# A change to a kernel

A Trainium2 kernel in raw Bass. Each change is traced through the code before it is run; then its result is given, and at the end why.

## The inputs

From the reference program:

~~~python
D_MODEL = 1024
BATCH = 1
SEQ = 256
DEPTH = 2
GRID_W = 64
CTX_LEN = 256
N_EVEN = (DEPTH + 1) // 2
N_ODD = DEPTH // 2
EPS = 1e-6
A_CH = D_MODEL // 2
CONV_K = 31
B_CH = D_MODEL // 2
B_HEADS = 8
B_HD = B_CH // B_HEADS
CHUNK = 128
IN_E = 2 * A_CH + 2 * B_CH
QK_NOPE = 128
QK_ROPE = 64
V_HD = 128
MLA_HEADS = D_MODEL // V_HD
Q_RANK = 384
KV_RANK = 256
IN_O = Q_RANK + KV_RANK + QK_ROPE
ROPE_AXIS = QK_ROPE // 2
ROPE_FREQS = ROPE_AXIS // 2
ROPE_BASE = 10000.0
Q_BLOCK = 128
ATTN_SCALE = (QK_NOPE + QK_ROPE) ** -0.5
D_FF = 2816
N_EXPERTS = 8
TOP_K = 2
D_EXPERT = 3584
DEPTH_2 = 1
HEAD_DIM = 64
ATTN_SCALE_2 = HEAD_DIM ** -0.5
SWA_HEADS = 8
SWA_KV_HEADS = 2
SWA_WINDOW = 128
SWA_Q = SWA_HEADS * HEAD_DIM
SWA_KV = SWA_KV_HEADS * HEAD_DIM
SSM_WIDTH = 512
SSM_GROUP = 16
SSM_GROUPS = SSM_WIDTH // SSM_GROUP
SSM_STATE = 64
DT_MIN = 0.001
DT_MAX = 0.1
MOBA_HEADS = 8
MOBA_KV_HEADS = 2
MOBA_BLOCK = 256
MOBA_TOPK = 3
MOBA_Q_CHUNK = 64
MOBA_Q = MOBA_HEADS * HEAD_DIM
def setup_inputs(seed=0):
    out = dict(first_inputs(seed))
    for name, value in second_inputs(seed + 1).items():
        if name != "x":
            out[name + "_2"] = value
    return out
def setup_inputs(seed=0):
    import zlib
    import numpy as np
    out = dict(_drawn_inputs(seed))
    spreads = {}
    factors = {'e_conv_b': 8.0,
     'e_ln_a_g': 7.093,
     'e_ln_a_b': 7.167,
     'e_ln_v_g': 8.0,
     'e_ln_v_b': 8.0,
     'e_b_s': 8.0,
     'o_g_q': 8.0,
     'o_g_kv': 8.0,
     'norm_mix_2': 5.911,
     'sinks_2': 77.425,
     'lam_re_2': 64.0,
     'lam_im_2': 37.52,
     'log_step_2': 39.384,
     'b_re_2': 52.28,
     'b_im_2': 53.024,
     'c_re_2': 52.872,
     'c_im_2': 51.68,
     'norm_ffn_2': 8.721,
     'norm_final_2': 22.541}
    for name, (base, spread) in spreads.items():
        noise = np.random.default_rng([zlib.crc32(name.encode()), seed]).standard_normal(out[name].shape)
        drawn = base * np.exp(spread * noise) if base else spread * noise
        out[name] = __import__('jax').numpy.asarray(drawn.astype(out[name].dtype))
    for name, factor in factors.items():
        out[name] = (out[name] * factor).astype(out[name].dtype)
    return out
~~~

## The kernel

This version passes the check below. Parts that the changes do not touch are left out, as marked.

~~~python
from contextlib import ExitStack
import numpy as np
import concourse.bass as bass
from concourse import mybir
F32 = mybir.dt.float32
F32R = mybir.dt.float32r
I32 = mybir.dt.int32
ALU = mybir.AluOpType
ACT = mybir.ActivationFunctionType
AX = mybir.AxisListType.X
P = 128
D = 1024
T = 256
KT = D // P
DEPTH = 2
EPS = 1e-6
CONV_K = 31
PAD = CONV_K // 2
B_HEADS = 8
MLA_HEADS = 8
NOPE, ROPE, V_HD = 128, 64, 128
# ... lines 22 to 28 left out
LIGHT_CAP = 64
# ... lines 30 to 32 left out
PAIRS = 2
SLOT_PLACE = (0, 5, 1, 6, 2, 3, 4, 7)
HEAD = 64
SCALE2 = HEAD ** -0.5
# ... lines 37 to 42 stand in the diff
RING = 3
SLOT = 4096
N_ADA = 24
CH_OUT0 = N_ADA
CH_UP, CH_DOWN, CH_KV, CH_Q, CH_UKV, CH_UQ, CH_WO = 26, 37, 43, 44, 45, 46, 48
# ... lines 48 to 111 left out
def columns(sizes):
    at, out = 0, {}
# ... lines 114 to 117 left out
CONST_COLS, N_CONST = columns([("ident", P), ("tri", P), ("iota", P), ("iota8", 8), ("swa_dist", 384),
# ... lines 119 to 125 left out
NORMS = [(KT, 2, True), (KT, 2, True), (KT, 2, True), (2, 2, False), (3, 1, False), (KT, 1, True),
         (KT, 2, False), (KT, 1, False), (KT, 1, False)]
(N_MIX0, N_FFN0, N_MIX1, N_KV, N_Q, N_MOE, N_MIX2, N_FFN2, N_END2) = range(9)
NORM_BANK = {N_FFN0: 0}
FOLDED = {N_FFN0: (4, 1), N_MIX1: (4, 2), N_MOE: (KT - 1, 3), N_FFN2: (KT - 1, 4)}
def tiles_before(n):
    return sum(kt for kt, _, _ in NORMS[:n])
def modulated_before(n):
    return sum(kt for kt, _, mod in NORMS[:n] if mod)
X_MIX0, X_FFN0, X_MIX1, X_MOE, X_MIX2, X_FFN2 = (KT * i for i in range(1, 7))
PROJ = ([(C2_A, "dup", 0, ("ka", 0)), (C2_A, "dup", 64, ("ka", 1)), (C2_A, "tok", 128, ("va", 0)),
# ... lines 137 to 148 left out
def build(nc, A, out):
    with ExitStack() as ctx:
        def sb(name, *shape, dt=F32):
            return ctx.enter_context(nc.sbuf_tensor(name, list(shape), dt))
        def sem(name):
            return ctx.enter_context(nc.semaphore(name))
        s_small_in = sem("small_in")
# ... lines 156 to 184 left out
        s_h_ready = sem("h_ready")
# ... lines 186 to 222 left out
        s_lat_ready = sem("lat_ready")
        s_lat_sb = sem("lat_sb")
        s_rot_ready = sem("rot_ready")
        s_kpe_ready = sem("kpe_ready")
        s_kn_ready = sem("kn_ready")
        s_kn_sb = sem("kn_sb")
        s_v_ready = sem("v_ready")
        s_v_sb = sem("v_sb")
        s_q_ready = sem("q_ready")
        s_q_sb = sem("q_sb")
        s_qr_ready = sem("qr_ready")
        s_s_ready = sem("s_ready")
        s_m_ready = sem("m_ready")
        s_exp_ready = sem("exp_ready")
        s_p_ready = sem("p_ready")
        s_pt_ready = sem("pt_ready")
        s_pt_sb = sem("pt_sb")
        s_pv_ready = sem("pv_ready")
        s_o_sb = sem("o_sb")
        s_wo_ready = sem("wo_ready")
# ... lines 243 to 311 left out
        psum = ctx.enter_context(nc.psum_tensor("psum", [P, 8, 512], F32))
        def bank(b):
            return psum[:, b, :]
        def bank2(b):
            return psum[:, b, :].rearrange("p (s t) -> p s t", s=2)
        with nc.sbuf_tensor("ring", [P, RING, SLOT], F32) as ring:
            pass
        ring_r = sb("ring_r", P, RING, SLOT, dt=F32R)
        X = sb("X", P, 2, KT, T)
        with nc.sbuf_tensor("H", [P, 2, KT, T], F32) as H:
            pass
        H_lo = sb("H_lo", P, 2, KT, T, dt=F32R)
        const = sb("const", P, N_CONST)
# ... lines 325 to 334 left out
        def cn(name):
            a, b = CONST_COLS[name]
            return const[:, a:b]
# ... lines 338 to 340 left out
        ident = cn("ident")
# ... lines 342 to 350 left out
        with nc.sbuf_tensor("region", [P, REGION], F32) as region:
# ... lines 352 to 397 left out
        probs, probsT = reg(0, 3, 512), reg(1536, 3, 4, P)
        q_lat = reg(4096, 1, 3, T)
        kv_lat = reg(4864, 2, 2, T)
        k_pe = reg(5888, 2, T)
        q_n, q_r = reg(6400, KT, T), reg(8448, KT, T)
        k_n = reg(10496, KT, 2, T)
        v_tok = reg(14592, 4, D)
        o_T = reg(18688, KT, T)
        rot_t = reg(20736, KT, T)
# ... lines 407 to 455 left out
        row_max, neg_max, row_sum = sm(36, 4), sm(40, 4), sm(44, 4)
# ... lines 457 to 469 left out
        def slot(n, k=KT, width=None):
            v = ring[:, n % RING, :]
            width = width or SLOT // k
            return v[:, 0:k * width].rearrange("p (k n) -> p k n", k=k)
# ... lines 474 to 478 left out
            return out_unit(q, ring_r)
        def cols(w, c, n, rows=None):
            w = w if rows is None else w[rows[0]:rows[1], :]
# ... lines 482 to 488 stand in the diff
                sp.dma_start(dst, src).then_inc(w_in[n % RING], 16)
            def ada(n):
                s, r = divmod(n, ADA_PART)
                put_in(n, slot(n, 2), cols(A["w_ada"][s // 3], 2048 * (s % 3), 2048, (256 * r, 256 * r + 256)))
            for n in range(N_ADA):
                if n == ADA_FIRST:
                    sp.wait_ge(s_norm_sum, 1)
                    sp.dma_start(z_gate, cols(A["e_w_in"][0], 512, 512)).then_inc(s_gate_in, 16)
                    sp.dma_start(z_val, cols(A["e_w_in"][0], 0, 512)).then_inc(s_val_in, 16)
                    sp.dma_start(z_v, cols(A["e_w_in"][0], 1536, 512)).then_inc(s_v_in, 16)
                    sp.dma_start(mixer_ln, A["mixer"][:, 0:1024]).then_inc(s_mixer_in, 16)
                if n == N_ADA - 4:
                    sp.wait_ge(s_z_ready, 12)
                    sp.dma_start(mixer_heads, A["mixer"][:, 1024:2560]).then_inc(s_heads_in, 16)
                if n == ADA_FIRST + 8:
                    sp.wait_ge(s_z_ready, 7)
                    sp.dma_start(z_u, cols(A["e_w_in"][0], 1024, 512)).then_inc(s_u_in, 16)
# ... lines 506 to 524 left out
            for q in range(6):
# ... lines 526 to 532 left out
                put_in(n, slot(n, (r1 - r0) // P, 512), cols(A["e_ffn_w2"][0], 512 * (q // 3), 512, (r0, r1)))
            sp.wait_ge(s_ffn_lo, down_split(3))
            put_in(CH_KV, slot(CH_KV, KT, 320), cols(A["o_w_in"][0], Q_RANK, KV_RANK + ROPE))
            sp.wait_ge(s_ffn_lo, down_split(4))
            put_in(CH_Q, slot(CH_Q, KT, Q_RANK), cols(A["o_w_in"][0], 0, Q_RANK))
            sp.wait_ge(s_ffn_lo, down_split(5))
            put_in(CH_UKV, slot(CH_UKV, 2, 2048), cols(A["o_w_ukv"][0], 0, 2048))
            for q in range(2):
                sp.wait_ge(s_lat_ready, 3 * (q + 1))
                put_in(CH_UQ + q, slot(CH_UQ + q, 3, 768), cols(A["o_w_uq"][0], 768 * q, 768))
            sp.wait_ge(s_v_ready, 8)
            put_in(CH_WO, slot(CH_WO), cols(A["o_w_o"][0], 0, 512))
            sp.wait_ge(s_q_ready, 4)
            put_in(CH_WO + 1, slot(CH_WO + 1), cols(A["o_w_o"][0], 512, 512))
            def expert(e, it, first=False):
                for j in range(PER_EXPERT):
                    if first and j < RING:
                        sp.wait_ge(*((s_q_ready, MLA_HEADS), (s_wo_ready, 4), (s_wo_ready, 8))[j])
                    else:
                        sp.wait_ge(s_split_lo, QUARTERS * it + 4 * (j - RING + 1))
                    n = N_FIRST + j
                    if j < UPS:
                        block, mat, part = up_chunk(j)
                        w = A["o_exp_w3" if mat else "o_exp_w1"][0, e]
                        if j < WIDE_UPS:
                            put_in(n, slot(n, 4, UP_WIDE), cols(w, UP_WIDE * block, UP_WIDE, (512 * part, 512 * part + 512)))
                        else:
                            put_in(n, slot(n), cols(w, UP_WIDE * block, 512))
                    else:
                        d = j - UPS
                        put_in(n, slot(n, 4, D), A["o_exp_w2"][0, e, 512 * d:512 * d + 512, :].rearrange(
# ... lines 564 to 572 left out
            def put_in2(n, dst, src):
                sp.dma_start(dst, src).then_inc(w2_in[n % RING], 16)
# ... lines 575 to 600 left out
            sp.wait_ge(s_h_ready, tiles_before(N_END2) + KT)
            sp.dma_start(out, H[:, 0, :, :].rearrange("p k t -> p (k t)")).then_inc(s_out_stored, 16)
            sp.wait_ge(s_out_stored, 16)
        @block.tensor
        def _(pe):
            def group(dst, pairs, arriving=None):
                for i, (lhsT, rhs) in enumerate(pairs):
                    if arriving is not None:
                        pe.wait_ge(s_h_ready, tiles_before(arriving) + i + 1)
                    mm = pe.matmul(dst, lhsT, rhs, start=(i == 0), stop=(i == len(pairs) - 1))
                return mm
# ... lines 612 to 618 left out
            def norm(n, squares):
                kt, sets, _ = NORMS[n]
# ... lines 621 to 625 left out
                    pe.wait_ge(s_folded, count)
                for k in [0] + list(range(together, kt)):
                    pe.wait_ge(s_norm_sq, tiles_before(n) + k + 1)
                    mm = pe.matmul(bank(NORM_BANK.get(n, 7))[:, 0:w], ones[:, :], squares[:, k, 0:w], start=(k == 0), stop=(k == kt - 1))
# ... lines 630 to 636 stand in the diff
                s, r = divmod(c, ADA_PART)
                pe.wait_ge(w_in[c % RING], landed(c))
                if r == 0 and s >= len(ADA_BANKS):
                    pe.wait_ge(s_ada_row, s - len(ADA_BANKS) + 1)
                w, b = slot(c, 2), ADA_BANKS[s % len(ADA_BANKS)]
                for k in range(2):
                    for g in range(COL_GROUPS):
                        mm = pe.matmul(psum[32 * g:32 * g + 32, b, :], silu_c[:, 2 * r + k, :], w[:, k, 512 * g:512 * (g + 1)],
# ... lines 645 to 658 left out
            for m in range(Z_GROUPS):
# ... lines 660 to 669 left out
                else:
# ... lines 671 to 675 left out
                    for k in range(KT):
                        if m == 0:
                            pe.wait_ge(s_h_ready, tiles_before(N_MIX0) + k + 1)
# ... lines 679 to 704 left out
            for q in range(8):
# ... lines 706 to 715 left out
                for i in range(4):
                    c = slice(i * P, (i + 1) * P)
                    for k in range(2):
                        at = 4 * half + 2 * kk + k
# ... lines 720 to 727 left out
            def ffn_up(c, cs):
                for i in range(2):
                    b = 2 * ((2 * cs + i) % 3)
                    pe.wait_ge(s_ffn_free, 2 * c + i + 1)
                    for u in range(FU_PAIR):
                        pe.wait_ge(s_ffn_lo, 8 * c + FU_PAIR * i + u + 1)
                        if cs == 0 and i == 0:
                            pe.wait_ge(s_h_ready, tiles_before(N_FFN0) + 2 * u + 2)
# ... lines 736 to 748 left out
            for half in range(2):
                pe.wait_ge(s_ffn_free, FT + 2 + half)
                for k in range(FT):
                    u = FU_UP + FU_DOWN * half + k
                    pe.wait_ge(s_ffn_lo, u + 1)
                    for i in range(4):
                        t = slice(P * i, P * i + P)
# ... lines 756 to 759 left out
            norm(N_MIX1, sq_ffn)
            n = CH_KV
            pe.wait_ge(w_in[n % RING], landed(n))
# ... lines 763 to 770 stand in the diff
                group(bank(3 + i)[:, 0:T], [(slot(n, KT, Q_RANK)[:, k, i * P:(i + 1) * P], H[:, 0, k, :]) for k in range(KT)]
                      ).then_inc(s_lat_ready, 1)
# ... lines 773 to 779 stand in the diff
            pe.wait_ge(s_kpe_ready, 1)
            w = slot(n, 2, 2048)
            for h in range(MLA_HEADS):
                if h >= 4:
                    pe.wait_ge(s_kn_sb, h - 3)
                group(bank2(h % 4), [(w[:, k, 256 * h:256 * h + P], kv_lat[:, :, k, :]) for k in range(2)]
                      ).then_inc(s_kn_ready, 1)
            for t in range(4):
                for half in range(2):
                    i = 2 * t + half
                    if i >= 3:
                        pe.wait_ge(s_v_sb, i - 2)
                    wv = [w[:, k, 1024 * half:1024 * half + 1024].rearrange("p (h c) -> p h c", h=4)[:, :, P:2 * P]
                          for k in range(2)]
                    group(psum[:, 4 + i % 3, :].rearrange("p (h c) -> p h c", h=4),
# ... lines 795 to 848 stand in the diff
                if i % 4 == 0:
                    pe.wait_ge(w_in[n % RING], landed(n))
                c = (i % 4) * P
                mm = group(bank(i)[:, 0:T], [(slot(n)[:, k, c:c + P], o_T[:, k, :]) for k in range(KT)])
                mm.then_inc(s_wo_ready, 1)
# ... lines 854 to 856 left out
            for t in range(2):
                mm = group(bank(0)[:, 8 * t:8 * t + 8], [(H[:, 0, k, t * P:(t + 1) * P],
# ... lines 859 to 869 left out
            group(bank(5)[:, 16:24], [(ones[:, :], mask8[:, 0, :]), (ones[:, :], mask8[:, 1, :])]).then_inc(s_rank_ready, 1)
# ... lines 871 to 887 left out
            def expert(it, light=None):
                def turn(h):
# ... lines 890 to 893 left out
                    for i in range(4):
# ... lines 895 to 897 left out
                        else:
                            for m, src in enumerate((e_h, e_b)):
                                at = T * m + LIGHT_CAP * i
# ... lines 901 to 970 left out
            for b in range(4):
                for j in range(2):
                    i = 2 * b + j
                    mm = pe.matmul(psum[:, 2 + b, j * T:(j + 1) * T], ye[:, i * P:(i + 1) * P], putT, start=True, stop=True)
                mm.then_inc(s_y_ready, 1)
            norm(N_MIX2, sq_both)
            def project(t):
                n, kind, c, _ = PROJ[t]
                if t in (ci[0] for ci in CHUNK_ITEMS):
                    pe.wait_ge(w2_in[n % RING], 16 * (n // RING + 1))
                if t == 1:
                    pe.wait_ge(s_norm_std, N_MIX2 + 1)
                if t >= 2:
                    pe.wait_ge(s_proj_sb, t - 1)
                w, b = slot(n), bank(6 + t % 2)
# ... lines 986 to 994 stand in the diff
                mm.then_inc(s_proj_ready, 1)
            def state_input(r):
                j = r // 2
# ... lines 998 to 1000 left out
                for v in range(2):
                    for i in range(2):
                        mm = pe.matmul(psum[:, 4 + v, i * T:(i + 1) * T], bb_T[:, v, 2 * r + i, :], u_T[:, j, :],
                                       start=True, stop=True)
                mm.then_inc(s_xs_ready, 1)
            def state_output(j):
# ... lines 1007 to 1012 left out
                group(bank(3)[:, T:2 * T], pairs + [(diag_d[:, j, :], u_T[:, j, :])]).then_inc(s_y_psum, 1)
# ... lines 1014 to 1017 left out
            def scores(a):
                q, k, _, rows, g = head_parts(a)
# ... lines 1020 to 1022 left out
                pe.matmul(bank(a % 2)[:, P:P + T], q[rows, P:T], k[rows, g, :], start=True, stop=True).then_inc(s_as_ready, 1)
# ... lines 1024 to 1030 left out
            def values(a):
                _, _, v, rows, g = head_parts(a)
# ... lines 1033 to 1039 left out
                group(psum[rows, 3, P:T], [(w[0], pt[1]), (w[1], pt[2])]).then_inc(s_ao_ready, 1)
# ... lines 1041 to 1092 left out
            for i in range(8):
# ... lines 1094 to 1097 left out
                group(bank(i)[:, 0:T], [(slot(n)[:, k, c:c + P], mixed[:, k, :]) for k in range(KT)]).then_inc(s_wout_ready, 1)
# ... lines 1099 to 1138 left out
        def up_unit(c, u):
            k, at = 2 * (u % 4), P * (u // 4)
# ... lines 1141 to 1143 left out
        def ff1_unit(c, u):
            k, at = 4 * (u % 2), T * (u // 2)
# ... lines 1146 to 1151 left out
        def _(act):
# ... lines 1153 to 1157 left out
            def norm(n, src, squares, ready, dim, meanwhile=None, first=0):
                kt, sets, _ = NORMS[n]
# ... lines 1160 to 1165 left out
                act.activation(rstd[:, n % 2, 0:w], bank(NORM_BANK.get(n, 7))[:, 0:w], ACT.Sqrt, bias=EPS, scale=1.0 / dim
                               ).then_inc(s_norm_std, 1)
            def shift(n):
                kt, sets, _ = NORMS[n]
                layer, at = norm_place(n)
                for k in range(kt):
                    act.wait_ge(s_norm_scaled, modulated_before(n) + k + 1)
                    for s in range(sets):
                        a = act.activation(H[:, s, k, :], H[:, s, k, :], ACT.Identity, bias=mod[:, layer, at + k, s:s + 1])
                    a.then_inc(s_h_ready, 1)
            def updated(base):
                return lambda k: act.wait_ge(s_x_updated, base + k + 1)
# ... lines 1178 to 1184 stand in the diff
            act.wait_ge(s_ssm_theta2, 1)
            act.activation(mag, scr[:, 1, :], ACT.Exp).then_inc(s_ssm_sin, 1)
            act.wait_ge(s_ssm_theta2, 2)
# ... lines 1188 to 1190 left out
            def ada_row(s):
# ... lines 1192 to 1194 left out
                act.activation(ada_rows[:, s % RING, :], bank(ADA_BANKS[s % len(ADA_BANKS)]), ACT.Copy).then_inc(s_ada_row, 1)
            ada_row(0)
            def weights_hi(m):
# ... lines 1198 to 1202 left out
                act.activation(z_hi(m), z_unit(m), ACT.Copy).then_inc(s_z_hi, 1)
# ... lines 1204 to 1212 left out
            for m in range(Z_GROUPS):
                i, part = z_group(m)
                if part == 0:
                    act.wait_ge(s_z_ready, m + 1)
                    act.activation(gated(i), bank2(2 * (i % 2)), ACT.Sigmoid).then_inc(s_sig_ready, 1)
# ... lines 1218 to 1229 left out
                if m == Z_GROUPS - 2:
                    act.wait_ge(s_v_var, 1)
                    act.activation(v_rs, v_mv[:, :, 1], ACT.Sqrt, bias=EPS).then_inc(s_v_std, 1)
                    act.wait_ge(s_lna_sum, 1)
                    act.activation(rstd[:, 1, :], bank(LNA_BANK), ACT.Copy, scale=1.0 / 512).then_inc(s_lna_mean, 1)
            def out_weights_hi(q):
# ... lines 1236 to 1239 left out
                act.activation(out_hi[:, q % 4, :, :], out_unit(q), ACT.Copy).then_inc(s_out_hi, 1)
# ... lines 1241 to 1245 left out
            for i in range(4):
                act.wait_ge(s_bo_ready, i + 1)
                act.activation(cat_hi[:, 4 + i, :], u_out[:, i, :], ACT.Copy).then_inc(s_bo_hi, 1)
            act.wait_ge(s_lna_sum, 2)
            act.activation(rstd[:, 0, :], bank(LNA_BANK), ACT.Sqrt, bias=EPS, scale=1.0 / 512).then_inc(s_lna_std, 1)
# ... lines 1251 to 1255 left out
            for i in range(4):
                act.activation(cat_hi[:, i, :], conv_out[:, i, :], ACT.Copy).then_inc(s_cat_hi, 1)
# ... lines 1258 to 1289 left out
            for half in range(2):
                for k in range(FT):
# ... lines 1292 to 1297 left out
                    act.activation(g_hi[:, u % SPLIT, :], ffn_h[:, k, :], ACT.Copy)
                    act.activation(fw_hi[:, u % SPLIT, :], down_unit(half, k), ACT.Copy).then_inc(s_ffn_hi, 1)
                    if not half and k == 1:
                        ffn_silu(FT - 1, FT - 1)
                    if half and 7 <= k < 11:
                        square(N_MIX1, X, sq_ffn, updated(X_MIX0), k - 7)
            norm(N_MIX1, X, sq_ffn, updated(X_MIX0), D, first=4)
# ... lines 1305 to 1312 stand in the diff
            norm(N_KV, kv_lat, sq, turned_over, KV_RANK)
            norm(N_Q, q_lat, sq, turned_over, Q_RANK)
# ... lines 1315 to 1331 stand in the diff
                    act.wait_ge(s_pt_ready, v + 1)
                    if v >= 3:
# ... lines 1334 to 1342 stand in the diff
            for i in range(4):
                act.wait_ge(s_htok_t, i + 1)
                act.activation(h_hi[:, i // 2, 512 * (i % 2):512 * (i % 2) + 512], bank(1 + i), ACT.Copy).then_inc(s_htok_hi, 1)
            act.wait_ge(s_gap_ready, 1)
            act.activation(g2, gap, ACT.Exp).then_inc(s_gap_exp, 1)
            def tokens_hi(it):
                for b in range(2):
                    act.wait_ge(s_gather_ready, 2 * it + b + 1)
                    act.activation(x_hi[:, 4 * b:4 * b + 4, :].rearrange("p k s -> p (k s)"), bank(b), ACT.Copy).then_inc(s_xg_hi, 1)
            def expert(it, light=None):
                for q in range(QUARTERS):
# ... lines 1354 to 1359 left out
                    if q == YE_AT:
                        act.activation(ye[:, 0:512], bank(6), ACT.Copy).then_inc(s_ye_sb, 1)
                    if q == PUT_SB_AT:
                        act.wait_ge(s_put_turned, it + 1)
                        act.activation(putT, bank(6)[:, 0:T], ACT.Copy).then_inc(s_put_sb, 1)
                    if q == TOKENS_AT:
                        tokens_hi(it + 1)
                    if q in SILU_AT:
# ... lines 1368 to 1371 left out
                        act.activation(e_h[:, h % 2, :], bank(h % 2), ACT.Silu if light is None else ACT.Copy).then_inc(s_up_silu, 1)
                    if light is not None and q in EH_AT:
                        h = EH_AT[q]
                        act.wait_ge(s_quarter_used, QUARTERS * it + SPLIT + up_end(h // 2, 1))
                        act.activation(e_b[:, h % 2, :], bank(2 + h % 2 if h < TURNS - 1 else 2), ACT.Copy).then_inc(s_eh_ready, 1)
# ... lines 1377 to 1384 left out
                    if light is not None and q - 1 in HE_AT:
                        h = HE_AT[q - 1]
                        act.wait_ge(s_light_h, TURNS * light + h + 1)
                        act.activation(he_hi[:, 4 * h:4 * h + 4, 0:LIGHT_CAP], e_p[:, h % 2, :].rearrange("p (k s) -> p k s", k=4),
                                       ACT.Copy).then_inc(s_he_hi, 1)
# ... lines 1390 to 1402 left out
            act.activation(ye[:, 0:512], bank(6), ACT.Copy).then_inc(s_ye_sb, 1)
# ... lines 1404 to 1409 left out
            act.activation(rstd[:, 1, 0:T], bank(7)[:, 0:T], ACT.Sqrt, bias=EPS, scale=1.0 / D).then_inc(s_norm_std, 1)
# ... lines 1411 to 1428 left out
            def take_turned(a):
# ... lines 1430 to 1432 left out
                act.activation(pT2[:, a % 2, :], bank(2)[:, 0:384], ACT.Copy).then_inc(s_apt_sb, 1)
# ... lines 1434 to 1440 left out
            for r in range(ROUNDS + 1):
# ... lines 1442 to 1459 left out
                if r:
                    take_turned(2 * r - 1)
                    act.wait_ge(s_ao_ready, 2 * r)
                    dst = qa if r <= 4 else qm
                    act.activation(dst[:, (r - 1) % 4, :], bank(3)[:, 0:T], ACT.Copy).then_inc(s_ao_sb, 1)
# ... lines 1465 to 1477 left out
            for k in range(KT):
                act.wait_ge(s_h_ready, tiles_before(N_FFN2) + k + 1)
                act.activation(n_hi[:, k, :], H[:, 0, k, :], ACT.Copy).then_inc(s_n_hi_ready, 1)
# ... lines 1481 to 1490 left out
            def ff2(d, ds):
                for k in range(4):
# ... lines 1493 to 1497 left out
                    act.activation(f2_hi[:, k, :], ff2_unit(ds, k), ACT.Copy).then_inc(s_ff_hi, 1)
# ... lines 1499 to 1510 left out
        def _(dve):
            def norm(n, src, dst, g, signal):
                kt, sets, _ = NORMS[n]
# ... lines 1514 to 1522 left out
            def fold_squares(n, squares, k):
                dve.wait_ge(s_norm_sq, tiles_before(n) + k + 1)
# ... lines 1525 to 1530 left out
            def modulated(n):
                layer, at = norm_place(n)
# ... lines 1533 to 1541 left out
            def modulation(layer, first, last, gains, turned):
                dve.wait_ge(s_ada_cols, turned)
                b = pr("b_ada")[:, 48 * layer + first:48 * layer + last]
                at = 96 * layer
                dve.tensor_tensor(mod[:, layer, first:last, :],
                                  psum[:, 7, at + 2 * first:at + 2 * last].rearrange("p (v s) -> p v s", s=2),
                                  b.unsqueeze(2).broadcast_to([P, last - first, 2]), ALU.add).then_inc(s_mod_ready, 1)
                dve.drain()
                for w in gains:
                    i = 2 * layer + w
                    g = pr("norm_g")[:, 8 * i:8 * i + 8]
                    dve.scalar_tensor_tensor(gain[:, i, :, :], mod[:, layer, 24 * w + 8:24 * w + 16, :], 1.0,
                                             g.unsqueeze(2).broadcast_to([P, KT, 2]), ALU.add, ALU.mult)
# ... lines 1555 to 1559 left out
            dve.sem_inc(s_he_ready, 2)
            dve.sem_inc(s_ff1_free, 3)
            for t, place in enumerate(SLOT_PLACE):
                dve.memset(slot_place[:, t:t + 1], float(place))
# ... lines 1564 to 1570 stand in the diff
            dve.tensor_tensor(sc[1], lr, sc[0], ALU.mult).then_inc(s_ssm_theta2, 1)
            dve.tensor_tensor(sc[4], li, sc[0], ALU.mult)
            dve.drain()
            magic = 1.5 * 2.0 ** 23
# ... lines 1575 to 1620 left out
            for k in range(KT):
# ... lines 1622 to 1625 left out
                dve.tensor_tensor(H_lo[:, 0:2, k, :], H[:, 0:2, k, :], H_hi[:, 0:2, k, :].bitcast(F32), ALU.subtract
                                  ).then_inc(s_h_ready, 1)
            taps = pr("conv_w").rearrange("p (i k) -> p i k", i=4)
            conv = [conv_out[:, i, :].rearrange("p (s t) -> p s t", s=2) for i in range(4)]
            def conv_tap(step):
                pair, k = divmod(step, CONV_K)
# ... lines 1632 to 1641 left out
            for m in range(Z_GROUPS - 2):
                if m < 8 and m % 2:
# ... lines 1644 to 1646 left out
                    dve.tensor_tensor(gated(i), bank2(2 * (i % 2) + 1), gated(i), ALU.mult).then_inc(s_a_ready, 1)
# ... lines 1648 to 1667 left out
            dve.tensor_tensor(vln, vln, ln_v_b.unsqueeze(1).broadcast_to([P, 4, 512]), ALU.add).then_inc(s_v_ln, 4)
# ... lines 1669 to 1717 left out
            for k in range(KT):
# ... lines 1719 to 1722 left out
                x.then_inc(s_h_ready, 1)
# ... lines 1724 to 1749 left out
                        fold_squares(N_MIX1, sq_ffn, k - 10)
            for i in range(4, KT):
                add_gated(i, s_ffn_used, half_used(1), i - 4, 0, 40, 2)
# ... lines 1753 to 1780 stand in the diff
                    v = u - 1
                    c = slice(v % 4, v % 4 + 1)
                    dve.wait_ge(s_exp_ready, v + 1)
                    dve.reciprocal(row_sum[:, c], row_sum[:, c])
                    dve.drain()
                    dve.tensor_scalar(probs[:, v % 3, :], probs[:, v % 3, :], row_sum[:, c], None, ALU.mult).then_inc(s_p_ready, 1)
            for i in range(KT):
                add_gated(i, s_wo_ready, i + 1, i, 1, 16, 1)
# ... lines 1789 to 1791 left out
            iota8 = cn("iota8").unsqueeze(1).broadcast_to([P, 2, 8])
# ... lines 1793 to 1915 left out
            def add_y(it, b):
# ... lines 1917 to 1919 left out
                dve.tensor_tensor(y, y, bank2(2 + b), ALU.add).then_inc(s_y_added, 1)
# ... lines 1921 to 1983 left out
            for b in range(4):
                dve.wait_ge(s_y_ready, 4 * (n_light + PAIRS + N_HEAVY) + b + 1)
                for i in range(2):
                    add_expert(2 * b + i, bank2(2 + b)[:, i, :]).then_inc(s_x_updated, 1)
            dve.wait_ge(s_norm_sum, N_MIX2 + 1)
# ... lines 1989 to 1995 left out
            for k in range(KT):
                dve.scalar_tensor_tensor(H[:, 0, k, :], X[:, 0, k, :], gain12[:, k:k + 1], r12, ALU.mult, ALU.mult).then_inc(s_h_ready, 1)
            dve.wait_ge(s_norm_std, N_MIX2 + 1)
# ... lines 1999 to 2025 left out
            def state_scan(r, c):
                at = slice(c * SSM_L, (c + 1) * SSM_L)
# ... lines 2028 to 2121 left out
            for k in range(KT):
                dve.wait_ge(s_n_hi_ready, k + 1)
                dve.tensor_tensor(n_lo[:, k, :], H[:, 0, k, :], n_hi[:, k, :].bitcast(F32), ALU.subtract).then_inc(s_n_lo_ready, 1)
# ... lines 2125 to 2154 left out
        def _(pool):
# ... lines 2156 to 2199 left out
            for half in range(2):
                rows = slice(64 * half, 64 * half + 64)
# ... lines 2202 to 2211 left out
def constants():
    f = np.float32
    out = np.zeros((P, N_CONST), f)
    def put(name, v):
        a, _ = CONST_COLS[name]
# ... lines 2217 to 2226 left out
    rot = np.zeros((ROPE, ROPE), f)
# ... lines 2228 to 2265 left out
def kernel(**inputs):
# ... lines 2267 to 2271 left out
    arrays, A = {}, {}
    for name, value in given.items():
        a = np.ascontiguousarray(value)
        arrays[f"in_{name}"] = a
        A[name] = nc.dram_tensor(f"in_{name}", a.shape, mybir.dt.from_np(a.dtype), kind="ExternalInput").ap()
# ... lines 2277 to 2280 left out
~~~

## The check

Each version is built for the chip and then run in the instruction-level simulator with its race detector on. The run must end, and the outputs must be finite and agree with the reference within bounds. A version can fail by a data race, a semaphore race, a deadlock, NaN or inf, wrong values, a read of memory that it has not written, or a refusal by the build. The simulator fills memory that was never written with NaN and refuses most reads of bytes that still belong to an earlier tile. The race detector takes semaphore waits and drains, with what follows from them, as order. Queue order serves between TensorE's matmuls and transposes, except in the row-tile case below; on another engine it does not order a compute instruction's write after an earlier compute instruction's read, whatever the distance. It also counts as data races, when nothing orders them, two engines on one PSUM bank and 32-partition quadrant, reads included; two matmuls from different row tiles of one tiling mode into one bank and quadrant; and two Pool instructions in which different Q7 cores both read or both write the same 16 partitions, the cores being counted from each operand's start partition. A wait on an engine's compute instruction covers its earlier compute instructions. Most reads of SBUF or PSUM bytes last written under another tensor's name are refused, padding included.

## Change 1, to the kernel above

~~~diff
--- before.py
+++ after.py
@@ -37,6 +37,10 @@
 N_HEADS2 = 16
 SWA_WINDOW = 128
 SSM_TILES = 16
+UNITS = 2 * MLA_HEADS
+S_BANKS = (0, 1, 2, 7)
+def mla_unit(u):
+    return 2 * (u // 4) + u % 2, P * (u // 2 % 2)
 SSM_L = 128
 FF2 = 4096
 SLOPES = 2.0 ** (-8.0 * np.arange(1, N_HEADS2 + 1) / N_HEADS2)
@@ -482,7 +486,10 @@
             return w[:, bass.ds(c, n)].rearrange("(k p) n -> p k n", p=P)
         @block.sync
         def _(sp):
-            sp.dma_start(const[:, :], A["const"]).then_inc(s_small_in, 16)
+            own = CONST_COLS["rot"][0]
+            sp.dma_start(const[:, 0:own], A["const"][:, 0:own]).then_inc(s_small_in, 16)
+            for half in range(2):
+                sp.dma_start(const[64 * half:64 * half + 64, own:], A["const"][0:64, own:]).then_inc(s_small_in, 16)
             sp.dma_start(param[:, :], A["param"]).then_inc(s_small_in, 16)
             sp.dma_start(X[:, :, :, :], A["x"].rearrange("p (s k t) -> p s k t", s=2, k=KT)).then_inc(s_x_in, 16)
             def put_in(n, dst, src):
@@ -630,7 +637,7 @@
                 mm.then_inc(s_norm_sum, 1)
             def h_tiles(n):
                 pe.wait_ge(s_h_ready, tiles_before(n) + NORMS[n][0])
-            pe.wait_ge(s_small_in, 32)
+            pe.wait_ge(s_small_in, 64)
             pe.wait_ge(s_ones_ready, 1)
             norm(N_MIX0, sq)
             def ada(c):
@@ -763,8 +770,10 @@
             for i in range(2):
                 group(bank2(i), [(slot(n, KT, 320)[:, k, i * P:(i + 1) * P], H[:, :, k, :]) for k in range(KT)],
                       None if i else N_MIX1).then_inc(s_lat_ready, 1)
-            group(bank2(2)[0:64], [(slot(n, KT, 320)[:, k, 256:320], H[:, :, k, :]) for k in range(KT)]
-                  ).then_inc(s_lat_ready, 1)
+            for k in range(KT):
+                for rows in (slice(0, 64), slice(64, P)):
+                    mm = pe.matmul(bank2(2)[rows], slot(n, KT, 320)[:, k, 256:320], H[:, :, k, :], start=(k == 0), stop=(k == KT - 1))
+            mm.then_inc(s_lat_ready, 1)
             n = CH_Q
             pe.wait_ge(w_in[n % RING], landed(n))
             for i in range(3):
@@ -773,7 +782,9 @@
             norm(N_KV, sq)
             norm(N_Q, sq)
             pe.wait_ge(s_lat_sb, 6)
-            pe.matmul(psum[0:64, 2, 0:T], cn("rot")[0:64, :], k_pe[0:64, 0, :], start=True, stop=True).then_inc(s_rot_ready, 1)
+            for rows in (slice(0, 64), slice(64, P)):
+                mm = pe.matmul(psum[rows, 2, 0:T], cn("rot")[rows, :], k_pe[rows, 0, :], start=True, stop=True)
+            mm.then_inc(s_rot_ready, 1)
             n = CH_UKV
             pe.wait_ge(w_in[n % RING], landed(n))
             h_tiles(N_KV)
@@ -795,54 +806,60 @@
                           [(kv_lat[:, t // 2, k, (t % 2) * P:(t % 2 + 1) * P], wv[k]) for k in range(2)]
                           ).then_inc(s_v_ready, 1)
             h_tiles(N_Q)
-            for h in range(MLA_HEADS):
-                n = CH_UQ + h // 4
-                if h % 4 == 0:
+            for j in range(MLA_HEADS // 2):
+                n = CH_UQ + j // 2
+                if j % 2 == 0:
                     pe.wait_ge(w_in[n % RING], landed(n))
-                if h < 4:
-                    pe.wait_ge(s_kn_sb, h + 5)
+                if j < 2:
+                    pe.wait_ge(s_kn_sb, 2 * j + 6)
                 else:
-                    pe.wait_ge(s_q_sb, h - 3)
+                    pe.wait_ge(s_q_sb, j - 1)
                 w = slot(n, 3, 768)
-                c = 192 * (h % 4)
-                group(bank(h % 4)[:, 0:T], [(w[:, k, c:c + P], q_lat[:, 0, k, :]) for k in range(3)])
-                group(bank(h % 4)[0:64, T:2 * T], [(w[:, k, c + P:c + P + ROPE], q_lat[:, 0, k, :]) for k in range(3)]
-                      ).then_inc(s_q_ready, 1)
-            for i in range(4):
+                b, c = 2 * (j % 2), 384 * (j % 2)
+                for half in range(2):
+                    group(bank(b + half)[:, 0:T], [(w[:, k, c + 192 * half:c + 192 * half + P], q_lat[:, 0, k, :]) for k in range(3)])
+                for k in range(3):
+                    for half in range(2):
+                        at = c + 192 * half + P
+                        mm = pe.matmul(bank(b)[64 * half:64 * half + 64, T:2 * T], w[:, k, at:at + ROPE], q_lat[:, 0, k, :],
+                                       start=(k == 0), stop=(k == 2))
+                mm.then_inc(s_q_ready, 1)
+            for i in range(2):
                 pe.wait_ge(s_q_sb, 2 * i + 2)
-                if i < 3:
-                    pe.wait_ge(s_v_sb, 8)
-                else:
-                    pe.wait_ge(s_qr_ready, 1)
-                pe.matmul(psum[0:64, 4 + i % 3, :].rearrange("p (h t) -> p h t", h=2), cn("rot")[0:64, :],
-                          q_r[0:64, 2 * i:2 * i + 2, :], start=True, stop=True).then_inc(s_rot_ready, 1)
-            pe.wait_ge(s_q_sb, 8)
-            pe.wait_ge(s_qr_ready, 4)
-            UNITS = 2 * MLA_HEADS
-            for u in range(UNITS + 3):
+                pe.wait_ge(s_v_sb, 8)
+                for rows in (slice(0, 64), slice(64, P)):
+                    mm = pe.matmul(psum[rows, 4 + i, :].rearrange("p (h t) -> p h t", h=2), cn("rot")[rows, :],
+                                   q_r[rows, 2 * i:2 * i + 2, :], start=True, stop=True)
+                mm.then_inc(s_rot_ready, 1)
+            pe.wait_ge(s_q_sb, 4)
+            pe.wait_ge(s_qr_ready, 2)
+            for u in range(0, UNITS + 4, 2):
                 if u < UNITS:
-                    h, q0 = u // 2, (u % 2) * P
-                    if u >= 3:
+                    if u >= 4:
                         pe.wait_ge(s_exp_ready, u - 2)
-                    pe.matmul(bank2(u % 3), q_n[:, h, q0:q0 + P], k_n[:, h, :, :], start=True, stop=False)
-                    pe.matmul(bank2(u % 3), q_r[0:64, h, q0:q0 + P], k_pe[0:64, :, :], start=False, stop=True
-                              ).then_inc(s_s_ready, 1)
-                if 2 <= u < UNITS + 2:
-                    v = u - 2
-                    pe.wait_ge(s_p_ready, v + 1)
-                    if v >= 2:
-                        pe.wait_ge(s_pt_sb, v - 1)
-                    for i in range(4):
-                        mm = pe.transpose(psum[:, 3 + v % 2, i * P:(i + 1) * P], probs[:, v % 3, i * P:(i + 1) * P], ident)
-                    mm.then_inc(s_pt_ready, 1)
-                if u >= 3:
-                    v = u - 3
-                    h, q0 = v // 2, (v % 2) * P
-                    pe.wait_ge(s_pt_sb, v + 1)
-                    if h >= 2:
-                        pe.wait_ge(s_o_sb, h - 1)
-                    group(psum[:, 5 + h % 2, q0:q0 + P], [(v_tok[:, i, h * P:(h + 1) * P], probsT[:, v % 3, i, :]) for i in range(4)]
-                          ).then_inc(s_pv_ready, 1)
+                    for v in (u, u + 1):
+                        h, q0 = mla_unit(v)
+                        pe.matmul(bank2(S_BANKS[v % 4]), q_n[:, h, q0:q0 + P], k_n[:, h, :, :], start=True, stop=False)
+                    for v in (u, u + 1):
+                        h, q0 = mla_unit(v)
+                        rows = slice(64 * (h % 2), 64 * (h % 2) + 64)
+                        mm = pe.matmul(bank2(S_BANKS[v % 4]), q_r[rows, h // 2, q0:q0 + P], k_pe[rows, :, :], start=False, stop=True)
+                    mm.then_inc(s_s_ready, 2)
+                for v in (u - 2, u - 1):
+                    if 0 <= v < UNITS:
+                        pe.wait_ge(s_p_ready, v + 1)
+                        if v >= 2:
+                            pe.wait_ge(s_pt_sb, v - 1)
+                        for i in range(4):
+                            mm = pe.transpose(psum[:, 3 + v % 2, i * P:(i + 1) * P], probs[:, v % 3, i * P:(i + 1) * P], ident)
+                        mm.then_inc(s_pt_ready, 1)
+                    if 0 <= v - 1 < UNITS:
+                        h, q0 = mla_unit(v - 1)
+                        pe.wait_ge(s_pt_sb, v)
+                        if h >= 2:
+                            pe.wait_ge(s_o_sb, h - 1)
+                        group(psum[:, 5 + h % 2, q0:q0 + P], [(v_tok[:, i, h * P:(h + 1) * P], probsT[:, (v - 1) % 3, i, :]) for i in range(4)]
+                              ).then_inc(s_pv_ready, 1)
             pe.wait_ge(s_o_sb, MLA_HEADS)
             for i in range(8):
                 n = CH_WO + i // 4
@@ -986,9 +1003,12 @@
                 if kind == "feat":
                     mm = group(b[:, 0:T], [(w[:, k, c:c + P], H[:, 0, k, :]) for k in range(KT)])
                 elif kind == "dup":
-                    for half in range(2):
-                        mm = group(b[64 * half:64 * half + 64, 0:T], [(w[:, k, c:c + HEAD], H[:, 0, k, :]) for k in range(KT)],
-                                   None if t or half else N_MIX2)
+                    for k in range(KT):
+                        if t == 0:
+                            pe.wait_ge(s_h_ready, tiles_before(N_MIX2) + k + 1)
+                        for half in range(2):
+                            mm = pe.matmul(b[64 * half:64 * half + 64, 0:T], w[:, k, c:c + HEAD], H[:, 0, k, :],
+                                           start=(k == 0), stop=(k == KT - 1))
                 else:
                     for i in range(2):
                         mm = group(b[:, i * P:(i + 1) * P], [(H[:, 0, k, i * P:(i + 1) * P], w[:, k, c:c + P]) for k in range(KT)])
@@ -1178,7 +1198,7 @@
             def turned_over(k):
                 if k == 0:
                     act.drain()
-            act.wait_ge(s_small_in, 32)
+            act.wait_ge(s_small_in, 64)
             act.wait_ge(s_silu_zero, 1)
             act.activation(silu_c[:, :, 0:2], pr("c").rearrange("p (k s) -> p k s", k=KT), ACT.Silu).then_inc(s_silu_c, 1)
             act.activation(scr[:, 0, :], pr("log_step"), ACT.Exp).then_inc(s_ssm_theta, 1)
@@ -1305,8 +1325,7 @@
             shift(N_MIX1)
             for i in range(3):
                 act.wait_ge(s_lat_ready, i + 1)
-                dst = kv_lat[:, :, i, :] if i < 2 else k_pe[0:64, :, :]
-                act.activation(dst, bank2(i) if i < 2 else bank2(2)[0:64], ACT.Copy).then_inc(s_lat_sb, 1)
+                act.activation(kv_lat[:, :, i, :] if i < 2 else k_pe, bank2(i), ACT.Copy).then_inc(s_lat_sb, 1)
             for i in range(3):
                 act.wait_ge(s_lat_ready, i + 4)
                 act.activation(q_lat[:, 0, i, :], bank(3 + i)[:, 0:T], ACT.Copy).then_inc(s_lat_sb, 1)
@@ -1315,17 +1334,18 @@
             for h in range(MLA_HEADS):
                 act.wait_ge(s_kn_ready, h + 1)
                 act.activation(k_n[:, h, :, :], bank2(h % 4), ACT.Copy).then_inc(s_kn_sb, 1)
-            for h in range(MLA_HEADS):
-                act.wait_ge(s_q_ready, h + 1)
-                act.activation(q_n[:, h, :], bank(h % 4)[:, 0:T], ACT.Copy)
-                act.activation(q_r[0:64, h, :], bank(h % 4)[0:64, T:2 * T], ACT.Copy).then_inc(s_q_sb, 1)
-            UNITS = 2 * MLA_HEADS
+            for j in range(MLA_HEADS // 2):
+                act.wait_ge(s_q_ready, j + 1)
+                b = 2 * (j % 2)
+                for half in range(2):
+                    act.activation(q_n[:, 2 * j + half, :], bank(b + half)[:, 0:T], ACT.Copy)
+                act.activation(q_r[:, j, :], bank(b)[:, T:2 * T], ACT.Copy).then_inc(s_q_sb, 1)
             for u in range(UNITS + 3):
                 if u < UNITS:
                     act.wait_ge(s_m_ready, u + 1)
                     if u >= 3:
                         act.wait_ge(s_pt_ready, u - 2)
-                    act.activation(probs[:, u % 3, :], bank(u % 3), ACT.Exp, bias=neg_max[:, u % 4:u % 4 + 1],
+                    act.activation(probs[:, u % 3, :], bank(S_BANKS[u % 4]), ACT.Exp, bias=neg_max[:, u % 4:u % 4 + 1],
                                    scale=MLA_SCALE, accum_out=row_sum[:, u % 4:u % 4 + 1]).then_inc(s_exp_ready, 1)
                 if 2 <= u < UNITS + 2:
                     v = u - 2
@@ -1334,9 +1354,9 @@
                         act.wait_ge(s_pv_ready, v - 2)
                     act.activation(probsT[:, v % 3, :, :].rearrange("p i q -> p (i q)"), bank(3 + v % 2), ACT.Copy
                                    ).then_inc(s_pt_sb, 1)
-                if u >= 3 and (u - 3) % 2:
-                    h = (u - 3) // 2
-                    act.wait_ge(s_pv_ready, 2 * h + 2)
+                if u >= 3 and (u - 3) % 4 >= 2:
+                    h, _ = mla_unit(u - 3)
+                    act.wait_ge(s_pv_ready, u - 2)
                     act.activation(o_T[:, h, :], bank(5 + h % 2)[:, 0:T], ACT.Copy).then_inc(s_o_sb, 1)
             norm(N_MOE, X, sq_moe, updated(X_FFN0), D)
             shift(N_MOE)
@@ -1564,7 +1584,7 @@
             for t in range(N_ITEMS + 1):
                 heavy = t < N_EXPERTS and SLOT_PLACE[t] < N_HEAVY
                 dve.memset(heavy_off[:, t:t + 1], float(LIGHT_CAP) if heavy else 0.0)
-            dve.wait_ge(s_small_in, 32)
+            dve.wait_ge(s_small_in, 64)
             lr, li = pr("lam_re"), pr("lam_im")
             sc = [scr[:, i, :] for i in range(10)]
             dve.wait_ge(s_ssm_theta, 1)
@@ -1753,28 +1773,27 @@
             modulated(N_MIX1)
             norm(N_KV, kv_lat, kv_lat, column("g_kv"), s_h_ready)
             norm(N_Q, q_lat, q_lat, column("g_q"), s_h_ready)
-            cos, sin = cn("cos")[0:64, :], cn("sin")[0:64, :]
+            cos, sin = cn("cos"), cn("sin")
             dve.wait_ge(s_rot_ready, 1)
-            dve.tensor_tensor(rot_t[0:64, 0, :], psum[0:64, 2, 0:T], sin, ALU.mult)
-            dve.tensor_tensor(k_pe[0:64, 0, :], k_pe[0:64, 0, :], cos, ALU.mult)
-            dve.drain()
-            dve.tensor_tensor(k_pe[0:64, 0, :], k_pe[0:64, 0, :], rot_t[0:64, 0, :], ALU.add).then_inc(s_kpe_ready, 1)
+            dve.tensor_tensor(rot_t[:, 0, :], psum[:, 2, 0:T], sin, ALU.mult)
+            dve.tensor_tensor(k_pe[:, 0, :], k_pe[:, 0, :], cos, ALU.mult)
+            dve.drain()
+            dve.tensor_tensor(k_pe[:, 0, :], k_pe[:, 0, :], rot_t[:, 0, :], ALU.add).then_inc(s_kpe_ready, 1)
             for i in range(8):
                 dve.wait_ge(s_v_ready, i + 1)
                 dve.tensor_copy(v_tok[:, i // 2, 512 * (i % 2):512 * (i % 2) + 512], bank(4 + i % 3)).then_inc(s_v_sb, 1)
-            for i in range(4):
+            for i in range(2):
                 dve.wait_ge(s_rot_ready, i + 2)
                 pair = slice(2 * i, 2 * i + 2)
-                dve.tensor_tensor(rot_t[0:64, pair, :], bank2(4 + i % 3)[0:64], sin.unsqueeze(1).broadcast_to([64, 2, T]), ALU.mult)
-                dve.tensor_tensor(q_r[0:64, pair, :], q_r[0:64, pair, :], cos.unsqueeze(1).broadcast_to([64, 2, T]), ALU.mult)
-                dve.drain()
-                dve.tensor_tensor(q_r[0:64, pair, :], q_r[0:64, pair, :], rot_t[0:64, pair, :], ALU.add).then_inc(s_qr_ready, 1)
-            UNITS = 2 * MLA_HEADS
+                dve.tensor_tensor(rot_t[:, pair, :], bank2(4 + i), sin.unsqueeze(1).broadcast_to([P, 2, T]), ALU.mult)
+                dve.tensor_tensor(q_r[:, pair, :], q_r[:, pair, :], cos.unsqueeze(1).broadcast_to([P, 2, T]), ALU.mult)
+                dve.drain()
+                dve.tensor_tensor(q_r[:, pair, :], q_r[:, pair, :], rot_t[:, pair, :], ALU.add).then_inc(s_qr_ready, 1)
             for u in range(UNITS + 1):
                 if u < UNITS:
                     c = slice(u % 4, u % 4 + 1)
                     dve.wait_ge(s_s_ready, u + 1)
-                    dve.reduce_max(row_max[:, c], bank(u % 3), AX)
+                    dve.reduce_max(row_max[:, c], bank(S_BANKS[u % 4]), AX)
                     dve.drain()
                     dve.tensor_scalar(neg_max[:, c], row_max[:, c], -MLA_SCALE, None, ALU.mult).then_inc(s_m_ready, 1)
                 if u:
~~~

### Trace

1. Hunks, in order.
 - Constants: `UNITS`, `S_BANKS = (0, 1, 2, 7)` and `mla_unit` are added.
 - SP: the const load becomes three DMAs, so `s_small_in` totals 64.
 - PE, ACT, DVE: the start waits move from 32 to 64.
 - PE latent: `k_pe` is computed into both partition halves of bank 2.
 - PE rot for `k_pe`: two matmuls, one per half.
 - PE q: pairs `j` replace heads `h`. Banks 0 to 3, `s_q_ready`, `s_q_sb`, `s_kn_sb`.
 - PE rot for q: two rounds in banks 4 and 5.
 - PE attention: two units per trip. Score banks 0, 1, 2, 7; `s_s_ready` rises by 2.
 - PE `project`, kind "dup": k outside, half inside.
 - ACT: whole `k_pe` copy, pair copies of q, exp bank, `o_T` timing.
 - DVE: rope on 128 partitions, two q rounds, reduce bank.

2. Const load. `own = CONST_COLS["rot"][0]`; columns before it load on all rows, and columns from it on load rows 0:64 of DRAM into both halves. Three const DMAs plus `param` give 4 × 16 = 64, and all three printed waits say 64, the full total, so no partial count is taken for a landing. Which names follow "rot" is in left-out lines 119 to 125, so whether only rot, cos and sin are duplicated cannot be settled here. Any Pool wait on this semaphore is also left out.

3. `k_pe`. Matmuls write `bank2(2)[rows]` for rows 0:64 and 64:128, both with K=128, with start at k=0 in each half. Does the second start destroy the first half's sum? The Trainium skill's PSUM page limits the clear to the quadrants written, and the halves are different quadrants. This closes. ACT then copies all 128 partitions, all written. The rot pair uses row halves 0 and 64 into output halves 0 and 64: different row tiles, but different quadrants too. "dup" in `project` has the same shape as the latent change, and its `s_h_ready` wait for `N_MIX2` still precedes each k at t=0.

4. q pairs, banks. j=0 writes banks 0 and 1 after `s_kn_sb` 6 (k_n heads 4 and 5 copied); j=1 writes banks 2 and 3 after 8. j=2 reuses 0 and 1 after `s_q_sb` 1, j=3 reuses 2 and 3 after 2. The rope parts go into `bank(b)[64*half:..., T:2T]` after the nope group of that bank has finished; a start clears bits, not data. ACT reads all of it behind `s_q_ready` j+1. The banks are in order.

5. q pairs, counts. Before, `.then_inc(s_q_ready, 1)` ran for each of 8 heads, final value 8. Now `mm.then_inc(s_q_ready, 1)` stands after the loops inside `for j in range(MLA_HEADS // 2)`: values 1, 2, 3, 4, final value 4. Who else waits on `s_q_ready`? ACT waits j+1, at most 4. SP waits `sp.wait_ge(s_q_ready, 4)` before `CH_WO + 1` (49, ring slot 1). Chunk 46 in that slot is last read at j=1, so 4 is later than needed but is reached: j=2 and j=3 read chunk 47, already requested after `s_lat_ready` 6, which is still 3 + 3 increments.

6. The second SP wait on `s_q_ready` is `sp.wait_ge(*((s_q_ready, MLA_HEADS), (s_wo_ready, 4), (s_wo_ready, 8))[j])` in `expert`, at `first and j < RING`. For j=0 this is `s_q_ready >= 8`. No hunk touches the line, and `MLA_HEADS` is still 8. Can 4 become 8? The only printed increment is the one in step 5. The call of `expert` with `first=True` lies in left-out lines. Yet the three-entry tuple, one wait per ring slot freed by q and WO, serves only a first expert: the other branch at j=0, it=0 would ask for 4 × (0 − 2), a negative count that protects nothing. SP therefore stops before loading the first expert chunk. `put_in` for it never runs, its `w_in` never rises, and PE cannot get the first expert's weights. SP runs in order, so every later SP load and the final store of `out` are behind the wait too.

7. Does anything earlier stop first? q rot: `s_q_sb` 2 and 4 and `s_v_sb` 8 are reached; `s_rot_ready` runs 1, 2, 3, and DVE waits 1, then 2 and 3. `s_qr_ready` reaches 2, as PE now asks. `rot_t[:, 0, :]` is rewritten after the `k_pe` add read it: PE passed `s_kpe_ready` before raising `s_rot_ready` 2, so that order holds.

8. Scores. u=0: banks 0 and 1; u=2: banks 2 and 7; u=4: banks 0 and 1 after `s_exp_ready` 2; u=14: banks 2 and 7 after 12, covering units 10 and 11. Even heads read rows 0:64 and land in banks 0 or 2; odd heads read 64:128 and land in 1 or 7. So no two 64-row tiles meet in one bank. The full-height `q_n` matmul shares the bank, but in another tiling mode. Bank 7 was last used by norm `N_Q`, read before `h_tiles(N_Q)` is met. `then_inc(s_s_ready, 2)` sits on the later matmul, and the TensorE page of the Trainium skill says matmuls complete in program order.

9. Attention cycle. u=2: transpose 0, transpose 1, PV 0 after `s_pt_sb` 1, which ACT gives at its trip 2 after exp 2; unit 2's scores were issued at the top of this trip. u=8: PV 6 needs `s_pt_sb` 7 from ACT trip 8; exp 8 needs `s_pt_ready` 6, already given. u=18: PV 15 needs `s_pt_sb` 16 from ACT trip 17. `o_T` copies follow units 2, 3, 6, 7 up to 14, 15, and ACT's 19 trips reach unit 15. PV 4 (head 2) needs `s_o_sb` 1, given at ACT trip 5. No cycle is found, and `s_o_sb` reaches 8.

10. Small rings. `neg_max[:, u % 4]` is rewritten after `s_s_ready`, which lies behind exp of unit u−4. `probs` and `probsT` keep their three-slot waits with the same unit numbering. `mla_unit` is used for both the scores and PV, so heads and query halves agree.

11. Weighing. Attention and WO can run to their end: WO's two chunks are loaded before the stuck wait. The unmet wait of step 6 then holds on every schedule, since a total of 4 never meets 8. The hidden const columns are only a possible wrong-value or ordering risk. The forecast is a hang at the first expert's first weight load, with SP waiting on `s_q_ready`.

Verdict before the run: it deadlocks (chance of passing: 3 in 100).

### Result

The version deadlocked.

~~~text
DeadlockException: Deadlock detected!
simulate(): machine quiescent with 18 timeline(s) still parked — deadlock:
  The program has branches, so an instruction said to be still to come may never run.
  Core 0: SP is stuck at I-175 (DMACopy, kernel.py:496): q_ready (Sem176) is 4 and must be >= 8. Everything found on this core that adds to it has run; PE I-3788 (Matmult, kernel.py:824) is the last in program order.
  Core 0: DVE is stuck at I-14308 (TensorTensor, kernel.py:1947): split_hi (Sem203) is 0 and must be >= 1. ACT I-10411 (Activation, kernel.py:1378) would add 1, but comes 2 instructions after I-17797, where ACT is stuck; 335 more instructions would add to it.
  Core 0: PL is stuck at I
~~~

## Trying a fix

Step 6 found it: SP holds at q_ready 4, needing 8, the `MLA_HEADS` entry in `expert`; PE I-3788 gives the fourth and last increment. The wait must count pairs. `sp.wait_ge(s_q_ready, 4)` kept a head count too; chunk 46 is free at 2.

~~~diff
--- before.py
+++ after.py
@@ -550,10 +550,10 @@
             sp.wait_ge(s_v_ready, 8)
             put_in(CH_WO, slot(CH_WO), cols(A["o_w_o"][0], 0, 512))
-            sp.wait_ge(s_q_ready, 4)
+            sp.wait_ge(s_q_ready, 2)
             put_in(CH_WO + 1, slot(CH_WO + 1), cols(A["o_w_o"][0], 512, 512))
             def expert(e, it, first=False):
                 for j in range(PER_EXPERT):
                     if first and j < RING:
-                        sp.wait_ge(*((s_q_ready, MLA_HEADS), (s_wo_ready, 4), (s_wo_ready, 8))[j])
+                        sp.wait_ge(*((s_q_ready, MLA_HEADS // 2), (s_wo_ready, 4), (s_wo_ready, 8))[j])
                     else:
                         sp.wait_ge(s_split_lo, QUARTERS * it + 4 * (j - RING + 1))
~~~

At count 4 both query chunks have been read, so the first expert load is released after the last reader of chunk 47. At count 2 pairs 0 and 1 are done with chunk 46, and chunk 49 may take its slot. The remaining risk is what the stall hid: a left-out Pool wait on `s_small_in` still at 32, or a constant after "rot" that needs its own rows 64 to 127. It does not show in printed lines, so a pass is likely. Chance of passing: 84 in 100.

The patched version passed the check.

The pass confirms that the threshold of 8 caused the hang and that no second fault shows in the simulator; the patched version was not run on a chip. It is a cure: all four pairs are still awaited, and the change is kept whole. No run tested the wait of 2 alone. That "the first expert load is released after the last reader of chunk 47" guesses at the left-out value of `N_FIRST`.

## Why change 1 failed

A wait for at least a count above the total of all increments never ends, and a sequencer that runs in order stops there for good; the rule comes from the code's arithmetic. Before the change, one increment per head met the threshold of one per head. The Trainium skill's page on debugging hangs names unsatisfiable semaphore waits as a cause, so a chip would hang too (not run).

The trace in hindsight. Step 6 decided it, on the count made in step 5; both hold. The call of `expert` with `first=True` stood in left-out lines; step 6 inferred it from the tuple, and the stuck SP instruction bears it out. The doubt in step 2 about which constants lie after "rot" is not settled by the deadlock itself; the patched version's pass shows no fault from it in the simulator. Step 5's remark that 4 is "later than needed" agrees with the 2 of the patched version.

To carry over. When a loop is regrouped so that its semaphore rises once per pair instead of once per head, recount the final value and check it against every wait on that semaphore, including waits on other engines whose threshold is a constant such as `MLA_HEADS` in lines the diff does not touch.
